# A change to a kernel

A Trainium2 kernel in raw Bass. Each change is traced through the code before it is run; then its result is given, and at the end why.

## The inputs

From the reference program:

~~~python
D_MODEL = 1024
BATCH = 1
SEQ = 256
DEPTH = 2
N_A_LAYERS = DEPTH // 2
N_B_LAYERS = DEPTH - N_A_LAYERS
N_DENSE = (DEPTH + 1) // 2
N_MOE = DEPTH // 2
HGRN_HEADS = 8
HGRN_HEAD_DIM = D_MODEL // HGRN_HEADS
HGRN_CHUNK = 64
NSA_HEADS = 16
NSA_KV_HEADS = 4
NSA_HPG = NSA_HEADS // NSA_KV_HEADS
NSA_HEAD_DIM = D_MODEL // NSA_HEADS
N_BRANCH = 3
CMP_BLOCK = 32
CMP_STRIDE = 16
CMP_HIDDEN = 256
SLC_BLOCK = 64
SLC_TOP = 16
WINDOW = 512
Q_BLOCK = 128
REL_BUCKETS = 32
REL_MAX_DIST = 2048
FFN_DIM = 2816
N_EXPERTS = 8
TOP_K = 2
EXPERT_DIM = 3584
NORM_EPS = 1e-6
NEG_INF = -1e30
FORCE_BONUS = 1e4
kernel_name = "hybrid_hgrn2_nsa_yoco_moe"
_drawn_inputs = setup_inputs
def setup_inputs(seed: int = 0) -> dict:
    key = jax.random.key(seed)
    ks = jax.random.split(key, 32)
    f32 = jnp.float32
    H, dh, G = NSA_HEADS, NSA_HEAD_DIM, NSA_KV_HEADS
    def nrm(k, shape, fan_in):
        return jax.random.normal(k, shape, f32) * fan_in ** -0.5
    def gain(k, shape):
        return 1.0 + 0.02 * jax.random.normal(k, shape, f32)
    return {
        'x': jax.random.normal(ks[0], (BATCH, SEQ, D_MODEL), f32),
        'norm_mix_g': gain(ks[1], (DEPTH, D_MODEL)),
        'norm_ffn_g': gain(ks[2], (DEPTH, D_MODEL)),
        'a_w_in': nrm(ks[3], (N_A_LAYERS, D_MODEL, 4 * D_MODEL), D_MODEL),
        'a_w_out': nrm(ks[4], (N_A_LAYERS, D_MODEL, D_MODEL), D_MODEL),
        'a_onorm_g': gain(ks[5], (N_A_LAYERS, HGRN_HEAD_DIM)),
        'lb_param': 0.1 * jax.random.normal(ks[6], (DEPTH, D_MODEL), f32),
        'kv_norm_g': gain(ks[7], (D_MODEL,)),
        'w_kv': nrm(ks[8], (D_MODEL, N_BRANCH * 2 * G * dh), D_MODEL),
        'k_norm_g': gain(ks[9], (N_BRANCH, dh)),
        'cmp_pos_k': 0.02 * jax.random.normal(ks[10], (CMP_BLOCK, dh), f32),
        'cmp_w1_k': nrm(ks[11], (CMP_BLOCK * dh, CMP_HIDDEN), CMP_BLOCK * dh),
        'cmp_w2_k': nrm(ks[12], (CMP_HIDDEN, dh), CMP_HIDDEN),
        'cmp_pos_v': 0.02 * jax.random.normal(ks[13], (CMP_BLOCK, dh), f32),
        'cmp_w1_v': nrm(ks[14], (CMP_BLOCK * dh, CMP_HIDDEN), CMP_BLOCK * dh),
        'cmp_w2_v': nrm(ks[15], (CMP_HIDDEN, dh), CMP_HIDDEN),
        'b_w_in': nrm(ks[16], (N_B_LAYERS, D_MODEL, H * dh + N_BRANCH * H), D_MODEL),
        'b_w_out': nrm(ks[17], (N_B_LAYERS, H * dh, D_MODEL), H * dh),
        'b_qnorm_g': gain(ks[18], (N_B_LAYERS, dh)),
        'rel_bias': 0.2 * jax.random.normal(ks[19], (REL_BUCKETS, H), f32),
        'ffn_w_gu': nrm(ks[20], (N_DENSE, D_MODEL, 2 * FFN_DIM), D_MODEL),
        'ffn_w_down': nrm(ks[21], (N_DENSE, FFN_DIM, D_MODEL), FFN_DIM),
        'moe_router': nrm(ks[22], (N_MOE, D_MODEL, N_EXPERTS), D_MODEL),
        'moe_w_gu': nrm(ks[23], (N_MOE, N_EXPERTS, D_MODEL, 2 * EXPERT_DIM), D_MODEL),
        'moe_w_down': nrm(ks[24], (N_MOE, N_EXPERTS, EXPERT_DIM, D_MODEL), EXPERT_DIM),
    }
def setup_inputs(seed=0):
    import zlib
    import numpy as np
    out = dict(_drawn_inputs(seed))
    spreads = {}
    factors = {'kv_norm_g': 5.87,
     'k_norm_g': 4.062,
     'cmp_pos_k': 22.76,
     'cmp_pos_v': 35.645,
     'b_qnorm_g': 3.703}
    for name, (base, spread) in spreads.items():
        noise = np.random.default_rng([zlib.crc32(name.encode()), seed]).standard_normal(out[name].shape)
        drawn = base * np.exp(spread * noise) if base else spread * noise
        out[name] = __import__('jax').numpy.asarray(drawn.astype(out[name].dtype))
    for name, factor in factors.items():
        out[name] = (out[name] * factor).astype(out[name].dtype)
    return out
~~~

## The kernel

This version passes the check below. Parts that the changes do not touch are left out, as marked.

~~~python
import math
from contextlib import ExitStack
import numpy as np
import concourse.bass as bass
from concourse import mybir
F32 = mybir.dt.float32
F32R = mybir.dt.float32r
I32 = mybir.dt.int32
U32 = mybir.dt.uint32
ALU = mybir.AluOpType
ACT = mybir.ActivationFunctionType
AX = mybir.AxisListType
P = 128
D = 1024
KC = D // P
T = 256
TT = T // P
BANKS = 8
RING, SLOT = 6, 2048
PAIRS = 3
HEADS_A = 8
CH = 32
NCH = T // CH
PER_TILE = NCH // TT
MID = CH // 2 - 1
FFN = 2816
FK = FFN // P
HB, G, HP, DH = 16, 4, 4, 64
ORDER = tuple(reversed(range(TT)))
CMP, STRIDE, HID = 32, 16, 256
NCMP = T // STRIDE - 1
ROWS_C = HB // 2 * NCMP
BUCKETS, MAXDIST = 32, 2048
# ... lines 34 to 40 stand in the diff
TURNS = -(-T // TILE)
ITEMS = 16
assert E + 2 * T // TILE < ITEMS and TURNS == 3
GROUPS = TILE // 32
WIDE = 1792
TILES = ED // WIDE
QUARTER = WIDE // 4
ROWS_DN = WIDE // P
# ... lines 49 to 55 stand in the diff
ITEM += tile_chunks("up", 1) + tile_chunks("dn", 0, range(KC // 2, KC)) + tile_chunks("dn", 1)
PER_ITEM = len(ITEM)
LAG = 4
KEPT = 6
PARTS, HI_AT, LO_AT = 4, 8, 16
assert PER_ITEM % DEEP == 0
# ... lines 62 to 69 left out
def constants():
# ... lines 71 to 83 left out
    c["own"] = p[:, None] // NCMP == np.arange(HB // 2)[None, :]
    c["seen"] = (p[:, None] + P * np.arange(TT)[None, :]) >= CMP - 1
    return {k: v.astype(np.float32) for k, v in c.items()}
def layout(c):
    at, out = 0, {}
    for k, v in c.items():
        out[k] = (at, v.shape[1])
        at += v.shape[1]
    return out, at
# ... lines 93 to 96 left out
    win[BUCKETS] = np.where(dist >= 0, 0.0, NEG)
    return win
ROW_MIX, ROW_FFN, ROW_KV, ROW_LB = 0, 2 * KC, 4 * KC, 5 * KC
ROW_O, ROW_Q, ROW_K, ROW_POS = 7 * KC, 7 * KC + 1, 7 * KC + 2, 7 * KC + 5
# ... lines 101 to 106 stand in the diff
        if bank is None:
            bank = among[turn[0] % len(among)]
            turn[0] += 1
        jobs[name] = (bank, used[bank])
        used[bank] += 1
# ... lines 112 to 124 left out
        for tt in range(TT):
# ... lines 126 to 131 left out
    for tt in range(TT):
# ... lines 133 to 149 left out
    for br in (1, 2):
# ... lines 151 to 157 left out
        job(("qsum", b))
    job(("hid",), 2)
    job(("hidT",), 3)
# ... lines 161 to 171 stand in the diff
        job(("OT", n), 5 + n % 2)
    turn[0] = 0
    for b in range(4):
# ... lines 175 to 193 left out
def stream_table():
# ... lines 195 to 204 left out
    raw, pair, slots, pairs = {}, {}, [0] * RING, [0] * PAIRS
    for n, name in enumerate(names):
        raw[name] = (n % RING, slots[n % RING])
        slots[n % RING] += 1
        if name[0] != "w1":
            m = sum(pairs) % PAIRS
# ... lines 211 to 213 left out
def trunk(nc, ins, out):
    J, JBASE, JTURN, JPER = job_table()
    HALVES, RAW, RAW_BASE, PAIR, PAIR_BASE = stream_table()
    CPOS, CWIDTH = layout(constants())
    ctx = ExitStack()
    with ctx:
# ... lines 220 to 223 left out
        ring = sb("ring", [P, RING, SLOT])
        with nc.sbuf_tensor("more", [P, 2 * PAIRS, SLOT], F32) as more:
            pass
        w_hi = sb("w_hi", [P, PAIRS, SLOT], F32R)
        w_lo = sb("w_lo", [P, PAIRS, SLOT], F32R)
        with nc.sbuf_tensor("between", [P, 2, KC * T], F32) as between:
# ... lines 230 to 232 left out
        with nc.sbuf_tensor("silu_g", [P, KC, T], F32) as silu_g:
# ... lines 234 to 236 left out
        xn = sb("xn", [P, KC, T])
# ... lines 238 to 247 left out
        with nc.sbuf_tensor("o_hi", [P, KC * T], F32R) as o_hi:
            with nc.sbuf_tensor("o_gap", [P, KC * T], F32):
                with nc.sbuf_tensor("o_lo", [P, KC * T], F32R) as o_lo:
                    pass
        arena = sb("arena", [P, AR])
        ps = ctx.enter_context(nc.psum_tensor("ps", [P, BANKS, 512], F32))
# ... lines 254 to 256 left out
        def K(name):
            at, n = CPOS[name]
            return const[:, at:at + n]
        def area(at, *shape, parts=P):
            n = int(np.prod(shape))
            assert at + n <= AR, (at, n)
            v = arena[0:parts, at:at + n]
            if len(shape) == 1:
                return v
            letters = "abcd"[:len(shape)]
            return v.rearrange(f"p ({' '.join(letters)}) -> p {' '.join(letters)}",
                               **{x: s for x, s in zip(letters[1:], shape[1:])})
        x_in = area(0, TT, D)
        rows = area(2048, P)
        x_sq = area(2176, D)
        x_unit = area(3200, TT, D)
# ... lines 273 to 277 left out
        VA = area(12288, TT, D)
        GA = silu_g[:, :, :].rearrange("p (a k) t -> p a (k t)", a=TT)
# ... lines 280 to 288 left out
        def state(g, a):
            if STATE_AT[g, a] is None:
                return xn[:, 2 * g - 2:2 * g, :].rearrange("p a t -> p (a t)").rearrange("p (h e) -> p h e", e=P)
# ... lines 292 to 296 left out
        biasrow = area(6400, 2 * T, parts=HB)
        OT = xn
        QT = area(0, KC, T)
# ... lines 300 to 305 left out
        BD = area(9088, HB, T)
        VB = area(13664, 2, TT, G * DH)
        GH, GHV = area(14688, 2, G * NCMP), area(13184, 2, HB * NCMP)
        KCT = area(14928, G * NCMP)
        KCZ = area(14988, G, 2, NCMP)
        VCZ = between[0:ROWS_C, 0, KC * T - HB // 2 * P:KC * T].rearrange("p (j n) -> p j n", j=HB // 2)
        gates = area(15244, TT, 3 * HB)
        GB = xn[:, KC - 1, :]
        BOTH = 64 + G * NCMP
        qsq = silu_g
        ksq = [silu_g[:, 4 + 2 * br:6 + 2 * br, :] for br in range(2)]
        kcsq = area(8192, G * NCMP)
        LB = area(4096, KEPT, 2, T)
        PTB = between[:, 1, :].rearrange("p (u n) -> p u n", u=4)
        PC = area(8512, TT, HB, NCMP)
        PCS = area(7168, 3, TT * HB)
        RM = area(7296, TT * HB, 2)
        RS = area(7360, TT * HB, 2)
        RW = area(7424, TT * HB, 2)
        PCT = area(7488, TT, 2, P, parts=ROWS_C)
        acc = area(2048, TT, D)
        x_rows, item_x = area(0, TT, D), area(8000, GROUPS, PIECE)
        squares = area(4096, 4, 512)
        tok_ssq, tok_rstd, tok_part = area(11122, 2, TT), area(11126, TT), area(11128, TT)
        XT = area(8768, GROUPS, KC, 32)
        SU = area(4096, GROUPS, QUARTER)
        HT = [between[:, j, 0:GROUPS * QUARTER].rearrange("p (a b t) -> p a b t", a=GROUPS, t=32) for j in range(TILES)]
# ... lines 333 to 339 stand in the diff
        row_f = area(7488, TT, 2)
        row_at = area(7492, TT, 2).bitcast(U32)
        third_row, row_turn = area(7512, E), area(7520, TT, E)
        row_gap, row_later = area(7504, TT, 1), area(7506, TT, 1)
# ... lines 344 to 358 left out
        bank_free = [sem(f"bank_free{b}") for b in range(BANKS)]
        slot_ready = [sem(f"slot_ready{s}") for s in range(RING)]
# ... lines 361 to 366 left out
        hi_ready = [sem(f"hi_ready{m}") for m in range(PAIRS)]
        lo_ready = [sem(f"lo_ready{m}") for m in range(PAIRS)]
        half_used, w1_used = sem("half_used"), sem("w1_used")
        x_hi_ready, x_lo_ready, hid_hi, hid_lo = sem("x_hi_ready"), sem("x_lo_ready"), sem("hid_hi"), sem("hid_lo")
# ... lines 371 to 385 left out
        gelu_ready, sq_b, rs_b, norm_b, gates_ready = [sem(n) for n in ("gelu_ready", "sq_b", "rs_b", "norm_b", "gates_ready")]
        pc_shift, pc_exp, pc_ready = sem("pc_shift"), sem("pc_exp"), sem("pc_ready")
        row_max, exp_done, weight_ready, p_ready, pv_done = [sem(n) for n in ("row_max", "exp_done", "weight_ready", "p_ready", "pv_done")]
# ... lines 389 to 394 left out
        more_ready = [sem(f"more_ready{s}") for s in range(DEEP - RING)]
        chunk_used, hidden_turned, x_turned = sem("chunk_used"), sem("hidden_turned"), sem("x_turned")
        stored = sem("stored")
        def free_bank(eng, job):
            b, k = J[job]
            if k:
                eng.wait_ge(bank_free[b], k)
            return b
        def filled(eng, job):
            b, k = J[job]
            eng.wait_ge(bank_full[b], k + 1)
            return b
        def evacuated(eng, job):
            b, k = J[job]
            eng.wait_ge(bank_free[b], k + 1)
        def halves_used(eng, name):
            if name[0] == "dn" and name[1] < FFN // 256 - 1:
                eng.wait_ge(half_used, name[1] + 1)
            elif name[0] == "dn":
# ... lines 414 to 421 left out
        SPLIT = [n for n in HALVES if n in PAIR]
        PAIR_USER = {m: [n for n in SPLIT if PAIR[n][0] == m] for m in range(PAIRS)}
# ... lines 424 to 449 left out
        def refill(make, eng, name):
            n = SPLIT.index(name) + PAIRS
# ... lines 452 to 455 left out
        FIRST_FREE = sorted(range(PAIRS), key=lambda m: SPLIT.index(PAIR_USER[m][-1]))
        def users_done(eng, m):
            halves_used(eng, PAIR_USER[m][-1])
# ... lines 459 to 461 left out
            return w_hi[:, m, :], w_lo[:, m, :]
        def chunk_slot(m):
            s = m % DEEP
# ... lines 465 to 471 stand in the diff
            return v
        CHUNK_AT = {name: m for m, name in enumerate(ITEM)}
        FILLS = {m: (kind, j, GROUPS - 1) for m, (kind, j, q) in enumerate(ITEM) if kind != "dn" and q == KC - 1}
        FILLS[PER_ITEM - 1] = ("y", 1)
        ALONE = [m for m in range(PER_ITEM) if m not in FILLS]
        def item_chunk_used(eng, m, i):
# ... lines 478 to 480 left out
            else:
                eng.wait_ge(chunk_used, ALONE.index(m) + 1 + i * len(ALONE))
        def kept(eng, i):
            eng.wait_ge(rows_free, i + 1)
        def bank_count(name, i):
            b, k = JTURN[name]
            return b, JBASE[b] + k + i * JPER[b]
        CMP_AT = [4 + HB // 2 * ORDER.index(tt) for tt in range(TT)]
        units = [(tt, h) for tt in ORDER for h in range(HB)]
        def pv_release(eng, u):
            if u % 8 == 7:
                filled(eng, ("OT", u // 8))
            else:
                eng.wait_ge(pv_done, u - u // 8 + 1)
        block = ctx.enter_context(nc.Block())
        @block.sync
        def _(sp):
            for tt in range(TT):
                sp.dma_start(x_in[:, tt, :], ins["x"][0, P * tt:P * tt + P, :]).then_inc(x_loaded[tt], 16)
# ... lines 500 to 505 left out
            def slot_read(old):
                if old in PAIR:
                    sp.wait_ge(lo_ready[PAIR[old][0]], PAIR[old][1] + 1)
                elif old[1] % 2 == 0:
                    sp.wait_ge(w1_used, 1)
                else:
                    filled(sp, ("hid",))
            def small_loads():
                def row_load(at, src):
                    sp.dma_start(rows[at:at + src.shape[0], 0:src.shape[1]], src).then_inc(rows_loaded, 16)
                sp.dma_start(const[:, 2 * P:CWIDTH], ins["tables"][:, 2 * P:CWIDTH]).then_inc(const_loaded, 16)
# ... lines 517 to 520 left out
                for half in range(2):
                    for at, src in ((ROW_Q, ins["b_qnorm_g"]), (ROW_K, ins["k_norm_g"])):
                        n = src.shape[0]
                        sp.dma_start(rows[at:at + n, DH * half:DH * half + DH], src).then_inc(rows_loaded, 16)
                row_load(ROW_POS, ins["cmp_pos_k"].rearrange("(a b) d -> a (b d)", b=2))
                row_load(ROW_POS + CMP // 2, ins["cmp_pos_v"].rearrange("(a b) d -> a (b d)", b=2))
                sp.dma_start(w_router[:, :, :], ins["moe_router"][0].rearrange("(k p) e -> p k e", p=P)).then_inc(small_loaded, 16)
                sp.dma_start(w_gate[:, :, :], ins["b_w_in"][0].rearrange("(k p) n -> p k n", p=P)[:, :, D:D + 3 * HB]).then_inc(small_loaded, 16)
                for s, n in enumerate(("cmp_w2_k", "cmp_w2_v")):
                    for twice in range(2):
                        sp.dma_start(w2[:, s, :, twice, :], ins[n].rearrange("(k p) d -> p k d", p=P)).then_inc(small_loaded, 16)
                sp.dma_start(tb[0:BUCKETS, :], ins["rel_bias"]).then_inc(small_loaded, 16)
                sp.dma_start(x_gain[:, :], ins["norm_ffn_g"][1].rearrange("(p k) -> p k", k=KC)).then_inc(small_loaded, 16)
            for n, name in enumerate(HALVES):
                s, _k = RAW[name]
                if n == PAIRS:
                    small_loads()
                if n >= RING:
                    old = HALVES[n - RING]
# ... lines 540 to 543 left out
                if kind in which:
                    sp.dma_start(by_cols, columns(w_in, which[kind] * D + 256 * c, 256)).then_inc(slot_ready[s], 16)
                elif kind == "mixA":
                    sp.dma_start(by_cols, columns(w_out_a, 256 * c, 256)).then_inc(slot_ready[s], 16)
                elif kind in ("ga", "up"):
                    at = (FFN if kind == "up" else 0) + 256 * c
                    sp.dma_start(by_cols, columns(gu, at, 256)).then_inc(slot_ready[s], 16)
                elif kind == "dn":
                    sp.dma_start(by_rows, down[256 * c:256 * c + 256, :].rearrange("(k p) n -> p k n", p=P)).then_inc(slot_ready[s], 16)
                elif kind in ("kv0", "k", "v"):
                    at = 512 * c + (256 if kind == "v" else 0) if kind != "kv0" else 256 * c
                    sp.dma_start(by_cols, columns(kv, at, 256)).then_inc(slot_ready[s], 16)
                elif kind == "qB":
                    sp.dma_start(by_cols, columns(w_b, 256 * c, 256)).then_inc(slot_ready[s], 16)
                elif kind == "w1":
                    w1 = ins["cmp_w1_k" if c < 2 else "cmp_w1_v"].rearrange("(a k p) n -> a p k n", a=2, p=P)
                    sp.dma_start(by_cols, w1[c % 2]).then_inc(slot_ready[s], 16)
                else:
                    sp.dma_start(by_cols, columns(w_out_b, 256 * c, 256)).then_inc(slot_ready[s], 16)
            evacuated(sp, ("down", 3))
            for n in range(E + 2 * T // TILE):
                sp.dma_start(item_rows.ap()[n], hT[0:TILE, 0:KC // 2, :].rearrange("p c t -> p (c t)")).then_inc(rows_set, 16)
            e_gu, e_down = ins["moe_w_gu"][0], ins["moe_w_down"][0]
            def load_item(i, e, slot_free):
                w_gu = e_gu[bass.ds(e, 1)].rearrange("o (p k) n -> p (o k) n", p=P)
                w_dn = e_down[bass.ds(e, 1)].rearrange("o (j p r) d -> p (o j) (r d)", j=TILES, p=P)
                for m, (kind, j, q) in enumerate(ITEM):
                    v, ready, _before = chunk_slot(m)
                    slot_free(m, i)
                    if kind == "dn":
                        sp.dma_start(v, w_dn[:, j, WIDE * q:WIDE * q + WIDE]).then_inc(ready, 16)
                    else:
                        at = (ED if kind == "up" else 0) + WIDE * j
                        sp.dma_start(v, w_gu[:, q, at:at + WIDE]).then_inc(ready, 16)
            def after_dense(m, i):
# ... lines 579 to 586 stand in the diff
                n, i = (m - DEEP, i) if m >= DEEP else (m - DEEP + PER_ITEM, i - 1)
                item_chunk_used(sp, n, i)
            load_item(0, 0, after_dense)
            with sp.Fori(1, E) as i:
                load_item(i, i, after_item)
            sp.wait_ge(routed, 1)
            n_items = sp.value_load(route[0:1, ITEMS:ITEMS + 1], min_val=E, max_val=ITEMS - 1)
            with sp.If(n_items > E):
                with sp.Fori(E, n_items) as i:
                    e = sp.value_load(route[0:1, bass.ds(i, 1)], min_val=0, max_val=E - 1)
                    load_item(i, e, after_item)
            for tt in range(TT):
                sp.wait_ge(combined, tt + 1)
                sp.dma_start(out[0, P * tt:P * tt + P, :], acc[:, tt, :]).then_inc(stored, 16)
            sp.wait_ge(stored, 16 * TT)
        @block.gpsimd
        def _(pool):
# ... lines 604 to 619 left out
            def add_squares(s):
                pool.wait_ge(squared, 4 * s)
                pool.tensor_tensor(xn[:, 0:4, :], xn[:, 0:4, :], xn[:, 4:8, :], ALU.add).then_inc(pool_added, 1)
                pool.wait_ge(pool_added, s)
                pool.tensor_tensor(xn[:, 0:2, :], xn[:, 0:2, :], xn[:, 2:4, :], ALU.add).then_inc(squares_added, 1)
# ... lines 625 to 633 left out
            pool.tensor_tensor(w_gate[:, :, :], w_gate[:, :, :], mix_gain.unsqueeze(2).to_broadcast([P, KC, 3 * HB]), ALU.mult).then_inc(gate_folded, 1)
# ... lines 635 to 637 left out
            pool.dma_start(scratch.ap().rearrange("p h x -> h p x"),
                           biasrow[:, 0:row].unsqueeze(1).to_broadcast([HB, COPIES, row])).then_inc(rows_out, 16)
            add_squares(2)
            pool.wait_ge(rows_out, 16)
            for p in range(0, P, COPIES):
                pool.dma_start(BD[p:p + COPIES, :, :], bass.AP(scratch, P - 1 - p, [[HB * row - 1, COPIES], [row, HB], [1, T]])).then_inc(bias_in, 16)
# ... lines 644 to 656 left out
            def by_parity(keys, half, br, r):
                return keys[half, br, :, :].rearrange("p (j r) t -> p r j t", r=2)[:, r, :, :]
            for br in range(2):
                pool.wait_ge(keys_scaled, br + 1)
# ... lines 661 to 667 stand in the diff
            steps = [0]
            def link(ins_):
                steps[0] += 1
                ins_.then_inc(pool_step, 1)
                pool.wait_ge(pool_step, steps[0])
# ... lines 673 to 767 left out
        def _(act):
            steps = [0]
            def link(ins_):
                steps[0] += 1
                ins_.then_inc(act_step, 1)
                act.wait_ge(act_step, steps[0])
# ... lines 774 to 784 left out
            def square_all():
                for b in range(4):
                    act.activation(xn[:, 2 * b:2 * b + 2, :], hT[:, 2 * b:2 * b + 2, :], ACT.Square).then_inc(squared, 1)
            def token_factors(s):
# ... lines 789 to 791 left out
                act.activation(rstd[:, :], ps[:, b, 0:T], ACT.Ln, bias=eps[:, :], scale=1.0 / D).then_inc(bank_free[b], 1)
# ... lines 793 to 936 left out
            for b in range(4):
# ... lines 938 to 940 left out
                act.activation(qsq[:, 2 * b:2 * b + 2, :], QT[:, 2 * b:2 * b + 2, :], ACT.Square).then_inc(query_squared, 1)
# ... lines 942 to 970 left out
            for s in range(len(units) + LAG):
                if s < len(units):
                    w = P * (units[s][0] + 1)
                    for br in range(2):
# ... lines 975 to 979 left out
                        act.activation(v, v, ACT.Exp, bias=RM[:, s, br:br + 1], scale=-1.0, accum_out=RS[:, s, br:br + 1]).then_inc(exp_done, 1)
# ... lines 981 to 987 left out
                if s in CMP_AT:
                    tt = CMP_AT.index(s)
                    act.wait_ge(pc_shift, ORDER.index(tt) + 1)
# ... lines 991 to 1024 left out
            for tt in range(TT):
                act.activation(tok_rstd[:, tt:tt + 1], tok_ssq[:, 1, tt:tt + 1], ACT.Ln, bias=tok_part[:, tt:tt + 1], scale=1.0 / D).then_inc(act_step, 1)
# ... lines 1027 to 1060 left out
        def _(dve):
            steps = [0]
            def link(ins_):
                steps[0] += 1
                ins_.then_inc(dve_step, 1)
                dve.wait_ge(dve_step, steps[0])
# ... lines 1067 to 1079 left out
            for c in range(KC):
# ... lines 1081 to 1084 left out
                if c % 2 == 1:
                    last.then_inc(x_lo_ready, 1)
            def x_lo_of(v):
                x_pieces[0] += 1
                dve.wait_ge(x_hi_ready, x_pieces[0])
                dve.tensor_tensor(x_lo[:, v[0]], v[1], x_hi[:, v[0]].bitcast(F32), ALU.subtract).then_inc(x_lo_ready, 1)
# ... lines 1091 to 1094 left out
            def scaled_lo(gain):
                for b in range(4):
# ... lines 1097 to 1101 left out
                    last.then_inc(x_lo_ready, 1)
# ... lines 1103 to 1139 left out
            def states(tt, a):
                dve.wait_ge(dec_ready, a + 1)
                for c in range(PER_TILE):
# ... lines 1143 to 1147 left out
                    for n in range(4):
                        at = (4 * a + n) * NCH + g
# ... lines 1150 to 1152 left out
            def gated_heads(b):
                a = b // 2
                evacuated(dve, ("g", b))
                for tt in range(TT):
                    k = filled(dve, ("O", tt, a))
                    for h in (2 * b, 2 * b + 1):
                        at = HEADS_A * tt + h
# ... lines 1160 to 1165 left out
            def heads_lo(b):
                x_pieces[0] += 1
                dve.wait_ge(x_hi_ready, x_pieces[0])
                dve.scalar_tensor_tensor(o_lo[:, 512 * b:512 * b + 512], ps[:, 6 + b % 2, :], cols[:, ROW_O:ROW_O + 1],
                                         o_hi[:, 512 * b:512 * b + 512].bitcast(F32), ALU.mult, ALU.subtract).then_inc(x_lo_ready, 1)
# ... lines 1171 to 1201 left out
            def residual(name):
                for b in range(4):
# ... lines 1204 to 1208 left out
                    if name == "mixB" and b == 2:
                        dve.wait_ge(tok_squared, 2)
                        dve.tensor_scalar(tok_part, tok_ssq[:, 0, :], 1.0 / D, EPS, ALU.mult, ALU.add).then_inc(tok_part_ready, 1)
# ... lines 1212 to 1237 left out
            dve.tensor_copy(biasrow, ps[0:HB, k, :]).then_inc(bank_free[k], 1)
# ... lines 1239 to 1247 left out
            for br in (1, 2):
# ... lines 1249 to 1257 left out
                for par in range(2):
                    half = slice(DH * par, DH * par + DH)
                    last = dve.scalar_tensor_tensor(KT[half, br - 1, :, :].rearrange("p (j r) t -> p r j t", r=2)[:, par],
                                                    key_scaled[half, br - 1, :, :], cols[half, ROW_K + br:ROW_K + br + 1],
                                                    ksq[br - 1][half], ALU.mult, ALU.mult)
                last.then_inc(keys_scaled, 1)
            def query_scaled(b):
                k = filled(dve, ("qB", b))
                dve.tensor_tensor(QT[:, 2 * b:2 * b + 2, :], by_token(k), per_token, ALU.mult).then_inc(bank_free[k], 1)
            query_scaled(0)
            refill(make_lo, dve, ("qB", 0))
            for s in range(2):
                dve.wait_ge(shifted, 16 * 8)
                for g in range(G):
                    src = X2[:, s, g, :]
                    src = bass.AP(src.tensor, src.offset, [src.ap[0], [2, CMP // 2], [STRIDE, NCMP]])
                    at = ROW_POS + s * CMP // 2
                    dve.tensor_tensor(RC[:, s, :, NCMP * g:NCMP * g + NCMP], src,
                                      cols[:, at:at + CMP // 2].unsqueeze(2).to_broadcast([P, CMP // 2, NCMP]),
# ... lines 1277 to 1280 left out
            link(dve.tensor_scalar(gates, gates, 1.0, None, ALU.add))
            link(dve.reciprocal(gates, gates))
            link(dve.tensor_scalar(cols[:, ROW_Q:ROW_Q + 1], cols[:, ROW_Q:ROW_Q + 1], DH ** -0.5, None, ALU.mult))
            for b in range(4):
# ... lines 1285 to 1287 left out
                dve.scalar_tensor_tensor(QT[:, v, :], QT[:, v, :], cols[:, ROW_Q:ROW_Q + 1], qsq[:, v, :], ALU.mult, ALU.mult).then_inc(norm_b, 1)
            def biased(s):
                tt, h = units[s]
                w = P * (tt + 1)
                k = filled(dve, ("L", s))
# ... lines 1293 to 1299 stand in the diff
                    else:
                        last.then_inc(bank_free[k], 1)
            dve.wait_ge(bias_in, 16 * P // COPIES)
            for n in range(3):
# ... lines 1304 to 1306 left out
            def cmp_scores(tt):
                pc = PC[:, tt, :, :]
                mx = PCS[:, 0, HB * tt:HB * tt + HB]
# ... lines 1310 to 1313 left out
                k = filled(dve, ("LC", tt))
                dve.tensor_tensor(pc[:, :, 0:reach], ps[:, k, 0:HB * NCMP].rearrange("p (h m) -> p h m", m=NCMP)[:, :, 0:reach],
                                  bass.AP(BD.tensor, BD.offset + ends, [BD.ap[0], [T, HB], [STRIDE, reach]]),
                                  ALU.add).then_inc(bank_free[k], 1)
                evacuated(dve, ("LC", tt))
                link(dve.reduce_max(mx, pc, AX.X))
                dve.tensor_sub(pc, pc, mx.unsqueeze(2).to_broadcast([P, HB, NCMP])).then_inc(pc_shift, 1)
            def cmp_weights(tt):
                pc = PC[:, tt, :, :]
                sm, wt = PCS[:, 1, HB * tt:HB * tt + HB], PCS[:, 2, HB * tt:HB * tt + HB]
                dve.wait_ge(pc_exp, ORDER.index(tt) + 1)
                link(dve.reduce_sum(sm, pc, AX.X))
                link(dve.reciprocal(wt, sm))
# ... lines 1327 to 1333 stand in the diff
                    dve.tensor_copy(PCT[:, tt, :, :], ps[0:ROWS_C, k, 0:T].rearrange("p (a t) -> p a t", a=2)).then_inc(bank_free[k], 1)
                if s == 1:
                    dve.wait_ge(rs_b, 7)
                    evacuated(dve, ("kc",))
                    dve.wait_ge(keys_zero, 1)
                    for par in range(2):
                        half = slice(DH * par, DH * par + DH)
                        last = dve.scalar_tensor_tensor(KCZ[half, :, par, :], KCT[half].rearrange("p (g n) -> p g n", g=G), cols[half, ROW_K:ROW_K + 1],
                                                        kcsq[half].rearrange("p (g n) -> p g n", g=G), ALU.mult, ALU.mult)
                    last.then_inc(norm_b, 1)
                if s == 4:
                    k = filled(dve, ("vc",))
                    wide = [ROWS_C, HB // 2, DH]
# ... lines 1347 to 1352 left out
                    lo_part(dve, ("mixB", 2), s - LO_AT)
                if 2 < s < len(units):
                    biased(s)
                if s in CMP_AT:
# ... lines 1357 to 1372 stand in the diff
            residual("mixB")
            k = filled(dve, ("logits",))
            dve.tensor_copy(lg, ps[:, k, 0:TT * E].rearrange("p (a e) -> p a e", a=TT)).then_inc(bank_free[k], 1)
            evacuated(dve, ("logits",))
# ... lines 1377 to 1386 left out
            dve.tensor_copy(acc[:, 0, 512:D], ps[:, HTOK[1], :]).then_inc(bank_free[HTOK[1]], 1)
# ... lines 1388 to 1407 left out
            dve.reciprocal(tw[:, :, 1:2], tw[:, :, 1:2]).then_inc(top_sig, 1)
# ... lines 1409 to 1446 left out
        def _(pe):
            ident, ones, halves = K("ident"), K("ones"), K("halves")
            def mm(o, w, x, start, stop, **kw):
                return pe.matmul(o, w, x, start=start, stop=stop, **kw)
# ... lines 1451 to 1493 left out
            def project(name, wait_x):
# ... lines 1495 to 1497 left out
                def sweep(weights, part, first, final):
                    for m in range(2):
                        for c in range(KC):
                            if wait_x and m == 0 and c % 2 == 0 and weights is w_hi:
                                pe.wait_ge(x_lo_ready if part else x_hi_ready, x_pieces[0] + c // 2 + 1)
# ... lines 1503 to 1555 left out
            def chunk_scores():
# ... lines 1557 to 1560 left out
                for tt in range(TT):
                    for h in range(HEADS_A):
                        at = CH * (HEADS_A * tt + h)
# ... lines 1564 to 1586 left out
            def heads_turned(b):
                if b >= 2:
                    pe.wait_ge(x_lo_ready, 4 + b - 1)
# ... lines 1590 to 1628 left out
            def down(j):
                pair = pair_ready(pe, ("dn", j))
                pe.wait_ge(hid_lo, j + 1)
                for k in range(2):
                    first, final = j == 0 and k == 0, j == FFN // 256 - 1 and k == 1
                    h = [hid[:, j % 2, part, T * k:T * k + T] for part in range(2)]
                    for m in range(KC):
                        b = J[("down", m // 2)][0]
                        w = [v[:, D * k + P * m:D * k + P * m + P] for v in pair]
# ... lines 1638 to 1642 left out
            for j in range(FFN // 256 + 1):
# ... lines 1644 to 1648 left out
                if j == 1:
                    for n in range(4):
                        free_bank(pe, ("down", n))
# ... lines 1652 to 1654 left out
            b = free_bank(pe, ("biasw",))
            mm(ps[0:HB, b, :], tb[:, :], OH[:, 0:2 * T], True, True).then_inc(bank_full[b], 1)
# ... lines 1657 to 1659 left out
            for br in (1, 2):
# ... lines 1661 to 1663 left out
                b = free_bank(pe, ("ksum", br))
                mm(ps[:, b, :], halves, ksq[br - 1], True, True).then_inc(bank_full[b], 1)
            pe.wait_ge(gate_folded, 1)
            b = free_bank(pe, ("gate",))
# ... lines 1668 to 1672 left out
            for n in range(4):
                pe.wait_ge(query_squared, n + 1)
                b = free_bank(pe, ("qsum", n))
                mm(ps[:, b, :], halves, qsq[:, 2 * n:2 * n + 2, :], True, True).then_inc(bank_full[b], 1)
            def cmp_scores(tt, piece):
                pe.wait_ge(norm_b, 5)
                b = J[("LC", tt)][0] if piece else free_bank(pe, ("LC", tt))
                for j in range(HB // 4 * piece, HB // 4 * piece + HB // 4):
                    last = mm(ps[:, b, 2 * NCMP * j:2 * NCMP * j + 2 * NCMP], QT[:, j, P * tt:P * tt + P],
                              KCZ[:, 2 * j // HP, :, :], True, True)
                if piece:
                    last.then_inc(bank_full[b], 1)
            def scores(u):
                tt, h = units[u]
# ... lines 1687 to 1696 stand in the diff
                b = free_bank(pe, ("PCT", tt))
                for a in range(2):
                    last = pe.transpose(ps[0:ROWS_C, b, P * a:P * a + P], PC[:, tt, 8 * a:8 * a + 8, :].rearrange("p h n -> p (h n)"), ident)
                last.then_inc(bank_full[b], 1)
            def turned(u):
                tt = units[u][0]
                pe.wait_ge(p_ready, u + 1)
                pe.wait_ge(p2_ready, u + 1)
                b = free_bank(pe, ("PT", u)) if turned_with(u) == u else J[("PT", turned_with(u))][0]
                for br in range(2):
                    for s in range(tt + 1):
                        at = P * ((tt + 1) * br + s) + T * (u - turned_with(u))
                        last = pe.transpose(ps[:, b, at:at + P], LB[:, u % KEPT, br, P * s:P * s + P], ident)
                if tt or u % 2 == 1:
                    last.then_inc(bank_full[b], 1)
            def values(u):
                tt, h = units[u]
                g = h // HP
                b = J[("OT", u // 8)][0]
                if u % 8 == 0:
                    free_bank(pe, ("OT", u // 8))
                evacuated(pe, ("PCT", tt))
                evacuated(pe, ("vc",))
                out_at = P * (h // 2 % 4)
                mm(ps[:, b, out_at:out_at + P], VCZ[:, h // 2, :], PCT[:, tt, h // 8, :], True, False, skip_group_check=True)
                for n in range(2):
                    evacuated(pe, ("PT", turned_with(u + n)))
                for br in range(2):
                    for s in range(tt + 1):
                        at = P * ((tt + 1) * br + s)
                        final = br == 1 and s == tt
                        for n in range(2):
                            last = mm(ps[DH * n:DH * n + DH, b, out_at:out_at + P], VB[:, br, s, DH * g:DH * g + DH],
                                      PTB[:, (u + n) % 4, at:at + P], False, final, skip_group_check=True)
# ... lines 1731 to 1733 left out
            b = free_bank(pe, ("hid",))
            for half in range(2):
                w = [raw_arrived(pe, ("w1", 2 * s + half)).rearrange("p (k n) -> p k n", n=HID) for s in range(2)]
                for k in range(CMP // 4):
                    for s in range(2):
                        last = mm(ps[64 * s:64 * s + G * NCMP, b, 0:HID], RC[:, s, CMP // 4 * half + k, :], w[s][:, k, :],
                                  half == 0 and k == 0, half == 1 and k == CMP // 4 - 1, skip_group_check=True)
                last.then_inc(w1_used if half == 0 else bank_full[b], 1)
# ... lines 1742 to 1744 left out
            b = free_bank(pe, ("hidT",))
# ... lines 1746 to 1749 left out
            b = free_bank(pe, ("kc",))
            for m in range(2):
                last = mm(ps[:, b, 0:G * NCMP], w2[:, 0, m, :, :].rearrange("p a d -> p (a d)"), GH[:, m, :], m == 0, m == 1)
            last.then_inc(bank_full[b], 1)
            evacuated(pe, ("hidT",))
            b = free_bank(pe, ("vc",))
            for a in range(2):
                for m in range(2):
                    last = mm(ps[0:ROWS_C, b, DH * a:DH * a + DH], GHV[:, m, ROWS_C * a:ROWS_C * a + ROWS_C], w2[:, 1, m, 0, :], m == 0, m == 1)
# ... lines 1759 to 1761 left out
            mm(ps[:, b, 0:G * NCMP], halves, kcsq, True, True).then_inc(bank_full[b], 1)
# ... lines 1763 to 1800 left out
            logits(range(KC // 2, KC)).then_inc(bank_full[J[("logits",)][0]], 1)
# ... lines 1802 to 1806 left out
            mm(ps[:, b, 2 * E:3 * E], ones, mask[:, 1, :], False, True, skip_group_check=True).then_inc(bank_full[b], 1)
# ... lines 1808 to 1820 left out
            def item_products(i):
# ... lines 1822 to 1836 left out
                def down_row(j, r):
                    first, final = j == 0 and r == 0, j == TILES - 1 and r == ROWS_DN - 1
                    for a in range(GROUPS):
# ... lines 1840 to 1842 left out
                        at = PIECE * (a % 2)
# ... lines 1844 to 1887 left out
~~~

## The check

Each version is built for the chip and then run in the instruction-level simulator with its race detector on. The run must end, and the outputs must be finite and agree with the reference within bounds. A version can fail by a data race, a semaphore race, a deadlock, NaN or inf, wrong values, a read of memory that it has not written, or a refusal by the build. The simulator fills memory that was never written with NaN and refuses most reads of bytes that still belong to an earlier tile. The race detector takes semaphore waits and drains, with what follows from them, as order. Queue order serves between TensorE's matmuls and transposes, except in the row-tile case below; on another engine it does not order a compute instruction's write after an earlier compute instruction's read, whatever the distance. It also counts as data races, when nothing orders them, two engines on one PSUM bank and 32-partition quadrant, reads included; two matmuls from different row tiles of one tiling mode into one bank and quadrant; and two Pool instructions in which different Q7 cores both read or both write the same 16 partitions, the cores being counted from each operand's start partition. A wait on an engine's compute instruction covers its earlier compute instructions. Most reads of SBUF or PSUM bytes last written under another tensor's name are refused, padding included.

## Change 1, to the kernel above

~~~diff
--- before.py
+++ after.py
@@ -34,7 +34,6 @@
 COPIES = 16
 NEG = -1e30
 HUGE = 3.0e38
-BY_VECTOR = (0,)
 E, ED = 8, 3584
 EK = ED // P
 TILE = 96
@@ -49,7 +48,7 @@
 PIECE = D // 4
 PIECES = WIDE // PIECE
 assert WIDE * TILES == ED and PIECE * PIECES == WIDE and ROWS_DN * D == KC * WIDE
-DEEP = 12
+DEEP, ONCE = 16, 4
 def tile_chunks(kind, j, qs=range(KC)):
     return [(kind, j, q) for q in qs]
 ITEM = tile_chunks("gate", 0) + tile_chunks("up", 0) + tile_chunks("gate", 1) + tile_chunks("dn", 0, range(KC // 2))
@@ -101,6 +100,8 @@
 ROWS = ROW_POS + 2 * CMP * DH // P
 def turned_with(u):
     return u - u % 2 if ORDER[u // HB] == 0 else u
+def logits_at(u):
+    return u // 2 % 2 * T if u >= HB else 0
 def job_table():
     used, jobs, turn = [0] * BANKS, {}, [0]
     def job(name, bank=None, among=range(BANKS)):
@@ -161,11 +162,16 @@
     job(("kc",), 7)
     job(("vc",), 6)
     job(("kcsum",), 5)
-    for tt in ORDER:
-        job(("LC", tt), 7)
-        job(("PCT", tt), 7)
     for u in range(TT * HB):
-        job(("L", u), (0, 1, 4)[u % 3])
+        if u in (0, HB):
+            job(("LC", ORDER[u // HB]), 7)
+            job(("PCT", ORDER[u // HB]), 7)
+        if u < HB // 2:
+            job(("L", u), (0, 1, 4)[u % 3])
+        elif u < HB:
+            job(("L", u), (4, 0, 1, 7)[u % 4])
+        else:
+            job(("L", u), u % 2)
         if turned_with(u) == u:
             job(("PT", u), 2 + (u // 2 if ORDER[u // HB] == 0 else u) % 2)
     for n in range(TT * 2):
@@ -333,7 +339,9 @@
         yt = area(6144, GROUPS, PIECE)
         x_mark = area(7536, 1)
         sel = area(7168, TT, TILE)
-        picked_rows = [[area(11400 + 2048 * a + D * tt, D) for a in range(2)] for tt in range(TT)]
+        picked_rows = [[area(11400 * a + D * tt, D) for a in range(2)] for tt in range(TT)]
+        late_slots = [v[:, :, :].rearrange("p k t -> p (k t)")[:, 0:WIDE] for v in (silu_g, xn)]
+        late_slots += [area(11400 + WIDE * n, WIDE) for n in range(2)]
         at_row, row_hit = area(7424, TT, E), area(7440, TT, 2, E)
         first_row, second_row = area(7472, E), area(7480, E)
         spare = area(7500, 1)
@@ -465,7 +473,10 @@
             if s < RING:
                 return ring[:, s, 0:WIDE], slot_ready[s], RAW_BASE[s]
             s -= RING
-            return more[:, FIRST_FREE[s // 2] + PAIRS * (s % 2), 0:WIDE], more_ready[s], 0
+            if s < ONCE:
+                return late_slots[s], more_ready[s], 0
+            at = s - ONCE
+            return more[:, FIRST_FREE[at // 2] + PAIRS * (at % 2), 0:WIDE], more_ready[s], 0
         def chunk_arrived(eng, m, i):
             v, ready, before = chunk_slot(m)
             eng.wait_ge(ready, 16 * (before + m // DEEP + 1) + i * (16 * PER_ITEM // DEEP))
@@ -579,8 +590,12 @@
                 if m < RING:
                     old = [n for n in HALVES if RAW[n][0] == m][-1]
                     slot_read(old)
+                elif m == RING:
+                    sp.wait_ge(norm_b, 4)
+                elif m < RING + ONCE:
+                    sp.wait_ge(x_lo_ready, 24)
                 elif m < DEEP:
-                    users_done(sp, FIRST_FREE[(m - RING) // 2])
+                    users_done(sp, FIRST_FREE[(m - RING - ONCE) // 2])
                 else:
                     item_chunk_used(sp, m - DEEP, 0)
             def after_item(m, i):
@@ -661,7 +676,7 @@
                 pool.dma_start(by_parity(KT, low, br, 1), by_parity(KT, high, br, 1)).then_inc(keys_copied, 16)
                 pool.dma_start(by_parity(KT, high, br, 0), by_parity(KT, low, br, 0)).then_inc(keys_copied, 16)
             for u, (tt, h) in enumerate(units):
-                pool.wait_ge(weight_ready, u + 1)
+                pool.wait_ge(weight_ready, u // 2 + 1)
                 v = LB[:, u % KEPT, 1, 0:P * (tt + 1)]
                 pool.tensor_scalar(v, v, RW[:, u, 1:2], None, ALU.mult).then_inc(p2_ready, 1)
             pool.wait_ge(counted, 1)
@@ -1293,7 +1308,7 @@
                 if s >= KEPT:
                     filled(dve, ("PT", turned_with(s - KEPT)))
                 for br in range(2):
-                    last = dve.tensor_tensor_reduce(LB[:, s % KEPT, br, 0:w], ps[:, k, w * br:w * br + w], BD[:, h, T - w:T], -1.0, HUGE,
+                    last = dve.tensor_tensor_reduce(LB[:, s % KEPT, br, 0:w], ps[:, k, logits_at(s) + w * br:logits_at(s) + w * br + w], BD[:, h, T - w:T], -1.0, HUGE,
                                                     ALU.add, ALU.min, RM[:, s, br:br + 1])
                     if br == 0:
                         last.then_inc(row_max, 1)
@@ -1327,7 +1342,7 @@
                 link(dve.scalar_tensor_tensor(wt, gates[:, tt, :].rearrange("p (h b) -> p h b", b=3)[:, :, 0],
                                               K("seen")[:, tt:tt + 1], wt, ALU.mult, ALU.mult))
                 dve.tensor_tensor(pc, pc, wt.unsqueeze(2).to_broadcast([P, HB, NCMP]), ALU.mult).then_inc(pc_ready, 1)
-            for s in range(len(units) + 1):
+            for s in range(len(units) + 2):
                 if s - 3 in CMP_AT:
                     tt = CMP_AT.index(s - 3)
                     k = filled(dve, ("PCT", tt))
@@ -1357,16 +1372,17 @@
                     cmp_scores(CMP_AT.index(s))
                 if s - 1 in CMP_AT:
                     cmp_weights(CMP_AT.index(s - 1))
-                if s >= 1:
-                    u = s - 1
+                if s >= 3 and s % 2 == 1:
+                    u = s - 3
                     tt, h = units[u]
-                    dve.wait_ge(exp_done, 2 * u + 2)
-                    link(dve.reciprocal(RW[:, u, :], RS[:, u, :]))
-                    dve.tensor_tensor(RW[:, u, :], RW[:, u, :], gates[:, tt, 3 * h + 1:3 * h + 3], ALU.mult).then_inc(weight_ready, 1)
-                    dve.wait_ge(weight_ready, u + 1)
-                    for br in BY_VECTOR:
-                        v = LB[:, u % KEPT, br, 0:P * (tt + 1)]
-                        dve.tensor_scalar(v, v, RW[:, u, br:br + 1], None, ALU.mult).then_inc(p_ready, 1)
+                    dve.wait_ge(exp_done, 2 * u + 4)
+                    link(dve.reciprocal(RW[:, u:u + 2, :], RS[:, u:u + 2, :]))
+                    by_head = gates[:, tt, 3 * h:3 * h + 6].rearrange("p (n b) -> p n b", b=3)
+                    dve.tensor_tensor(RW[:, u:u + 2, :], RW[:, u:u + 2, :], by_head[:, :, 1:3], ALU.mult).then_inc(weight_ready, 1)
+                    dve.wait_ge(weight_ready, u // 2 + 1)
+                    for n in range(2):
+                        v = LB[:, (u + n) % KEPT, 0, 0:P * (tt + 1)]
+                        dve.tensor_scalar(v, v, RW[:, u + n, 0:1], None, ALU.mult).then_inc(p_ready, 1)
             pv_release(dve, len(units) - 3)
             input_lo(OT)
             dve.wait_ge(rows_set, 16 * (E + 2 * T // TILE))
@@ -1687,10 +1703,12 @@
                 w = P * (tt + 1)
                 pe.wait_ge(norm_b, h // 4 + 1)
                 for n in range(2):
-                    free_bank(pe, ("L", u + n))
+                    b, k = J[("L", u + n)]
+                    pe.wait_ge(bank_free[b], k - 1 if u > HB else k)
                 for n in range(2):
                     half, b = slice(DH * n, DH * n + DH), J[("L", u + n)][0]
-                    mm(ps[:, b, 0:2 * w].rearrange("p (b t) -> p b t", b=2), QT[half, h // 2, P * tt:P * tt + P],
+                    at = logits_at(u + n)
+                    mm(ps[:, b, at:at + 2 * w].rearrange("p (b t) -> p b t", b=2), QT[half, h // 2, P * tt:P * tt + P],
                        KT[half, 0:2, h // HP, 0:w], True, True).then_inc(bank_full[b], 1)
             def cmp_turned(tt):
                 pe.wait_ge(pc_ready, ORDER.index(tt) + 1)
~~~

### Trace

1. The diff, hunk by hunk.
   - `BY_VECTOR` goes.
   - `DEEP` 12 becomes 16, with `ONCE` = 4.
   - `logits_at` is new: a column offset in an L bank.
   - `job_table`: LC and PCT move into the unit loop at u = 0 and 16. L takes (0,1,4), then (4,0,1,7), then u%2.
   - `picked_rows` moves to area 0 and 11400. `late_slots` covers silu_g, xn and two arena pieces.
   - `chunk_slot` gets four late slots before the `more` slots.
   - `after_dense` gets waits for those slots, on `norm_b` and `x_lo_ready`.
   - Pool waits `weight_ready` once per pair.
   - `biased` reads at the `logits_at` column.
   - The DVE loop runs one trip longer, and weights are made per pair on odd s from 3.
   - `scores` waits k, or k-1 when u > HB, and writes at `logits_at`.

2. Does the deeper ring still build? ITEM is gate0 8, up0 8, gate1 8, dn 4, up1 8, dn 4, dn1 8, which is 48, and 48 % 16 = 0. `more_ready` has 16 - 6 = 10 entries, for s - RING = 0..9. Indices `at` = 0..5 give FIRST_FREE[0..2] and both halves of the 6 `more` rows. The late arena slots end at 11400 + 3584 = 14984. The old `picked_rows` ended at 11400 + 2048 + 2048 = 15496 and fitted, and the new one ends at 13448. silu_g and xn hold 2048 columns against 1792 used. This is consistent.

3. When do the late slots load? The SP queue takes m = 0..5 first through `slot_read`, which for a slot whose last half is in `PAIR` waits for that half's lo part, and `lo_part(dve, ("mixB", 2), s - LO_AT)` has LO_AT = 16. The silu_g load also waits `norm_b` 4, after the four query norms that read qsq. The xn and arena loads wait `x_lo_ready` 24. The exact numbering behind 24 lies in omitted lines, so it stays open. These loads fall behind the score loop's first half if that lo part holds one of the six slots.

4. Pair weights. At s = 3, u = 0, DVE waits `exp_done` 4 (units 0 and 1, two branches each), takes reciprocals of RS[0:2], multiplies by gates columns 1:3 and 4:6, and raises `weight_ready` to 1. Gates slice 3h:3h+6 with h = 0 covers heads 0 and 1. Unit pairs never straddle tt, as HB is even. At s = 33, the last trip of `range(34)`, u = 30 with h = 14 ends at column 48. Pool's `u // 2 + 1` matches. Does the two-step lag starve KEPT = 6? `biased(6)` needs PT 0, whose weights came at s = 3; `biased(8)` needs PT 2, from s = 5; `biased(7)` needs PT 1, also from s = 3. The lag closes.

5. Bank jobs by hand. ORDER is (1, 0), so units 0..15 are tt = 1 and 16..31 are tt = 0. L banks for u = 0..7: 0,1,4,0,1,4,0,1. For u = 8..15: 4,0,1,7,4,0,1,7. For u ≥ 16: 0,1,0,1 and on. With kc as job B on bank 7, its sequence is now kc = B, LC1 = B+1, PCT1 = B+2, L11 = B+3, L15 = B+4, LC0 = B+5, PCT0 = B+6.

6. Does the consumer take bank 7 in that sequence? `CMP_AT = [4 + HB // 2 * ORDER.index(tt) for tt in range(TT)]` is unchanged and gives [12, 4]. On DVE, `if s in CMP_AT:` then `cmp_scores(CMP_AT.index(s))` runs LC1 at s = 4 and LC0 at s = 12. PCT1 is copied at s = 7, where `s - 3 in CMP_AT`. L11 is read by `biased(11)` at s = 11. L15 is read by `biased(15)` at s = 15. So DVE wants LC0 at s = 12, before L15, while the table puts L15 before LC0.

7. Follow the counts. At s = 12, `cmp_scores(0)` does `k = filled(dve, ("LC", tt))`, that is `bank_full[7] >= B+6`. By then the evacuations on bank 7 are kc, LC1, PCT1 and L11, so `bank_free[7]` = B+4. If PE comes to `scores(14)` before LC0, it can fill L15: `scores(14)` has u = 14, not above HB, and waits bank_free[7] ≥ B+4, which is met, bringing bank_full[7] to B+5. For LC0, PE's `cmp_scores` piece 0 calls `free_bank`, which waits `bank_free[7] >= B+5`. The missing increment is L15's `last.then_inc(bank_free[k], 1)` in `biased(15)`, three DVE trips after the wait in which DVE stands.

8. Could the omitted PE schedule rescue this? If PE issues LC0 before L15, the same `free_bank` still asks for B+5. If after, the same. Piece 1 takes the bank without a wait but comes after piece 0 on the in-order queue, and only it signals `bank_full`. Could another engine evacuate L15? `biased` on DVE is the printed reader of L and carries its `bank_free`. DVE instructions run in program order, its queue being strict FIFO in the Trainium skill's PSUM page, so s = 15 cannot pass s = 12. The cycle is DVE at LC0 → PE at LC0 → DVE's L15.

9. Half-bank logits. `scores(16)` has u = 16, so both banks wait the full k; the first k-1 case is `scores(18)`. There L18 writes columns 256..511 of bank 0 with only L13 required free, while DVE may still read L16 in columns 0..255. The Trainium skill's PSUM page says different engines on one bank and quadrant collide even at disjoint columns. Whether another wait orders them lies in the omitted PE loop. This would be a possible data race, but `scores(16)` needs L13 evacuated at s = 13, which lies past the stop at s = 12.

10. Weighing. The bank-7 cycle does not depend on timing: DVE needs LC0 at s = 12, LC0 needs L15 read at s = 15. The bank-0 sharing from u = 18 is possible and comes later, and the late-slot loads appear to come later too. Forecast: the run stops in a deadlock in the score loop.

Verdict before the run: it deadlocks (chance of passing: 4 in 100).

### Result

The version deadlocked.

~~~text
DeadlockException: Deadlock detected!
simulate(): machine quiescent with 53 timeline(s) still parked — deadlock:
  core 0 I-1259: parked on SemWait { wait: SyncWait { sync_type: semaphore, id: 202, ant_name: Some("weight_ready"), wait_mode: sem_ge_imm, wait_value: Some(6), wait_reg: None }, receive_overhead_ns: 35 }
  core 0 I-2155: parked on SemWait { wait: SyncWait { sync_type: semaphore, id: 197, ant_name: Some("pc_shift"), wait_mode: sem_ge_imm, wait_value: Some(2), wait_reg: None }, receive_overhead_ns: 8 }
  core 0 I-230: parked on SemWait { wait: SyncWait { sync_type: semaphore, id: 141, ant_name: Some("lo_ready2"), wait_mode: sem_ge_imm, wait_value: Some(22), wait_reg: None }, receive_overhead_ns: 0 }
[cut]
~~~

## Trying a fix

Steps 7 and 8 found it: `pc_shift` stays at 1, `weight_ready` at 5, because trip 12 needs LC0, which needs L15. `CMP_AT` 20 matches the table. Step 9's `k - 1` also admits PE beside a DVE read; three whole banks keep the lookahead without that overlap.

~~~diff
--- before.py
+++ after.py
@@ -172,5 +172,5 @@
             job(("L", u), (4, 0, 1, 7)[u % 4])
         else:
-            job(("L", u), u % 2)
+            job(("L", u), (0, 1, 4)[u % 3])
         if turned_with(u) == u:
             job(("PT", u), 2 + (u // 2 if ORDER[u // HB] == 0 else u) % 2)
@@ -497,5 +497,5 @@
             b, k = JTURN[name]
             return b, JBASE[b] + k + i * JPER[b]
-        CMP_AT = [4 + HB // 2 * ORDER.index(tt) for tt in range(TT)]
+        CMP_AT = [4 + HB * ORDER.index(tt) for tt in range(TT)]
         units = [(tt, h) for tt in ORDER for h in range(HB)]
         def pv_release(eng, u):
@@ -1705,5 +1705,5 @@
                 for n in range(2):
                     b, k = J[("L", u + n)]
-                    pe.wait_ge(bank_free[b], k - 1 if u > HB else k)
+                    pe.wait_ge(bank_free[b], k)
                 for n in range(2):
                     half, b = slice(DH * n, DH * n + DH), J[("L", u + n)][0]
~~~

L15 is read at trip 15, before LC0 at trip 20 and the PCT0 copy at trip 23, still ahead of unit 16's values if the omitted PE schedule follows `CMP_AT`. From unit 16 each score again waits at most for the unit two before its pair's first, on a whole bank. The omitted schedule and the late slots, hidden so far by the deadlock, remain the main risks; passing is somewhat likelier than not. Chance of passing: 64 in 100.

The patched version passed the check.

The pass confirms that the bank-7 cycle is gone, and the late slots and pair weights pass too; the patched version was not run on a chip. `CMP_AT` at 20 cures it by moving the LC0 pass eight trips later; the other two hunks do not touch that cycle, and `CMP_AT` was not run without them. No run tested the `k - 1` hunk alone. "keep the lookahead" is false: L19 now waits for L16, so half-bank sharing is given up, though `logits_at` stays. The forecast leaned on left-out PE lines. Numbering L15 on another bank would break the cycle in another place; that was not run.

## Why change 1 failed

The rule is the code's own semaphore count: where job k on a bank waits for k evacuations, numbering must follow the sequence in which the engines take the jobs. Before the change LC and PCT had bank 7 without any L job among them. A chip would hang too: the Trainium skill's page on debugging hangs names unsatisfiable semaphore waits as a cause.

The trace in hindsight. Steps 5 to 7 decided it: the numbering of bank 7, then s = 12 against s = 15. Steps 3 and 9 left doubts on omitted lines, namely the count 24 and PE's loop order. Step 1 is wrong in a detail that did not matter: Pool does not wait `weight_ready` once per pair but at every unit, for a count that rises once per pair. The late-slot waits and pair weights remain in the patched version, which settles those for the check. Step 9's half-bank race was neither reached nor run; the patched version lacks it, since L16 takes bank 1 and L18 bank 0, and every L job waits for its bank's full count.

To carry over. When jobs counted per PSUM bank are reordered or moved to a shared bank, list that bank's jobs by number beside the trips at which each consumer takes them; where a job waits for its bank's full count, numbering it behind one that is evacuated only after it, on the same engine or through other waits, makes a cycle.
